# A change to a kernel

A Trainium2 kernel in raw Bass. Each change is traced through the code before it is run; then its result is given, and at the end why.

## The inputs

From the reference program:

~~~python
D_MODEL = 1024
BATCH = 1
SEQ = 512
DEPTH = 2
N_EVEN = (DEPTH + 1) // 2
N_ODD = DEPTH // 2
HEAD_DIM = 64
D_CONV_A = D_MODEL // 2
N_FOX_HEADS = (D_MODEL // 2) // HEAD_DIM
D_FOX = N_FOX_HEADS * HEAD_DIM
SHORT_CONV_WIDTH = 3
CONFORMER_CONV_WIDTH = 31
BLOCK_Q = 128
_FF_RAW = -(-8 * D_MODEL // 3)
D_FF = -(-_FF_RAW // 256) * 256
RMS_EPS = 1e-6
LN_EPS = 1e-5
OFF_GB = 0
OFF_GC = OFF_GB + D_CONV_A
OFF_XA = OFF_GC + D_CONV_A
OFF_Q = OFF_XA + D_CONV_A
OFF_K = OFF_Q + D_FOX
OFF_V = OFF_K + D_FOX
OFF_F = OFF_V + D_FOX
D_IN_EVEN = OFF_F + N_FOX_HEADS
N_A_LAYERS = DEPTH // 2
N_B_LAYERS = DEPTH - N_A_LAYERS
HG_EXPAND = 128
HG_HEADS = D_MODEL // HG_EXPAND
HG_DV = D_MODEL // HG_HEADS
HG_CHUNK = 32
ATT_HEAD_DIM = 64
ATT_Q_HEADS = D_MODEL // ATT_HEAD_DIM
ATT_KV_HEADS = 2
ATT_GROUP = ATT_Q_HEADS // ATT_KV_HEADS
WINDOW = 128
D_FF_2 = 2816
CONV_WIDTH = 3
EPS = 1e-6
F32 = jnp.float32
_drawn_inputs = setup_inputs
def setup_inputs(seed=0):
    out = dict(first_inputs(seed))
    for name, value in second_inputs(seed + 1).items():
        if name != "x":
            out[name + "_2"] = value
    return out
def setup_inputs(seed=0):
    import zlib
    import numpy as np
    out = dict(_drawn_inputs(seed))
    spreads = {}
    factors = {'b_pw1': 4.04,
     'ln_b': 4.315,
     'hg_norm_2': 6.962,
     'hg_lb_logits_2': 8.0,
     'hg_out_norm_2': 8.0,
     'kv_norm_2': 8.0,
     'attn_norm_2': 8.0,
     'attn_sinks_2': 8.0,
     'ffn_norm_2': 5.213,
     'ffn_conv_b_2': 8.0,
     'final_norm_2': 2.837}
    for name, (base, spread) in spreads.items():
        noise = np.random.default_rng([zlib.crc32(name.encode()), seed]).standard_normal(out[name].shape)
        drawn = base * np.exp(spread * noise) if base else spread * noise
        out[name] = __import__('jax').numpy.asarray(drawn.astype(out[name].dtype))
    for name, factor in factors.items():
        out[name] = (out[name] * factor).astype(out[name].dtype)
    return out
~~~

## The kernel

This version passes the check below. Parts that the changes do not touch are left out, as marked.

~~~python
from contextlib import ExitStack
import concourse.bass as bass
from concourse import mybir
F32 = mybir.dt.float32
F32R = mybir.dt.float32r
U32 = mybir.dt.uint32
ALU = mybir.AluOpType
ACT = mybir.ActivationFunctionType
AX_X = mybir.AxisListType.X
P = 128
T = 512
D = 1024
KC = D // P
# ... lines 14 to 20 left out
SHORT_TAPS, LONG_TAPS, FFN_TAPS = 3, 31, 3
RMS_EPS, LN_EPS = 1e-6, 1e-5
LOW_ROW = 32
NEVER = -1e30
LEVELS = (1, 2, 4, 8, 16, 32, 64)
FINE = 6
# ... lines 27 to 40 stand in the diff
HT = T // 2
PAIRS = KC // 2
SLOT_PARTS = (
    ("a_q", 4), ("a_k", 4), ("a_v", 4), ("a_conv", 12), ("a_out", 8), ("a_ffn_in", 2 * FC), ("a_ffn_out", FC),
    ("b_in", 16), ("b_out", 8), ("b_ffn_in", 2 * FC), ("b_ffn_out", FC),
# ... lines 46 to 48 left out
def starts(parts):
    at, out = 0, {}
    for name, n in parts:
        out[name] = at
        at += n
    return out, at
SLOT, N_SLOTS = starts(SLOT_PARTS)
VEC_PARTS = (
    ("mix_pre", 16), ("mix_post", 16), ("ffn_pre", 16), ("ffn_post", 16),
    ("w_forget", KC * FOX_HEADS), ("b_forget", 1), ("short_conv", SHORT_TAPS * 4),
    ("b_pw1", 16), ("w_dw", LONG_TAPS * KC), ("b_dw", KC), ("ln_g", KC), ("ln_b", KC), ("b_pw2", KC),
# ... lines 60 to 63 left out
VEC, N_VEC = starts(VEC_PARTS)
# ... lines 65 to 68 left out
SQ, _ = starts([(s, KC) for s in ORDER])
LATE = ("a_post", "a_fpost", "b_post", "b_fpost", "final")
POSTS = LATE[:4]
ACC, _ = starts([(s, KC - 2 if s == "final" else 3 + 2 * 4 if s in POSTS else KC - 1) for s in STATS])
SUM, _ = starts([(s, 2 if s in POSTS else 1) for s in STATS])
USED, _ = starts([(s, KC) for s in DIRECT])
RS, _ = starts([(s, HG_HEADS if s == "c_head" else 2 if s in POSTS else 1) for s in ORDER])
SPLITS = ("a_pre", "a_gate", "a_fpre", "b_pre", "b_ln", "b_fpre", "c_pre", "c_out", "c_fpre", "d_kv", "d_q", "d_fpre")
HALVED = ("a_fpre", "b_pre", "b_fpre", "c_pre")
SPLIT, _ = starts([(s, 4 if s == "a_gate" else 2 * KC if s in HALVED else KC) for s in SPLITS])
VALUE, _ = starts([("a_gate", 4), ("b_ln", KC), ("c_out", KC)])
TOK, _ = starts([(s, 1) for s in ("a_pre", "c_pre")])
RESID, _ = starts([(s, KC) for s in ("a_mix", "a_ffn", "b_mix", "b_ffn", "c_mix", "c_ffn", "d_mix", "d_ffn")])
MADE_IN = ("a_mix", "a_ffn", "b_mix", "b_ffn")
NORMED, _ = starts([(s, KC) for s in MADE_IN])
MADE, _ = starts([(s, KC + 4) for s in MADE_IN])
OUT_HALF, _ = starts([(s, 3 if "ffn" in s else 2) for s in MADE_IN])
FULL, _ = starts([(s, 3 if s in "ab" else 6) for s in "abcd"])
HID, _ = starts([(s, FC) for s in "abcd"])
CONVG, _ = starts([(s, 2 * FC) for s in "cd"])
BOUNDARY = {
    "a_post": ("a_mix", "mix_post", 0, "a_fpre"), "a_fpost": ("a_ffn", "ffn_post", 0, "b_pre"),
    "b_post": ("b_mix", "mix_post", KC, "b_fpre"), "b_fpost": ("b_ffn", "ffn_post", KC, "c_pre"),
}
# ... lines 93 to 102 stand in the diff
            return where.enter_context(nc.sbuf_tensor(name, shape, dt))
        def sem(name):
            return ctx.enter_context(nc.semaphore(name))
        h = sb("h", [P, KC, T], F32)
# ... lines 107 to 115 left out
        ut = sb("ut", [P, 2, T], F32)
# ... lines 117 to 120 left out
        ident = identity[:, :]
# ... lines 122 to 143 left out
        with ExitStack() as conf:
            by = sb("by", [P, KC, T], F32, conf)
            bshift = sb("bshift", [P, T], F32, conf)
            bsum = sb("bsum", [P, T], F32, conf)
            bmean = sb("bmean", [P, T], F32, conf)
# ... lines 149 to 159 stand in the diff
            with ExitStack() as qk:
                cq = sb("cq", [P, HG_HEADS, T], F32, qk)
                ck = sb("ck", [P, HG_HEADS, T], F32, qk)
            ccat_hi = sb("ccat_hi", [P, KC, T], F32R, hgrn)
# ... lines 164 to 186 left out
        banks = ctx.enter_context(nc.psum_tensor("bank", [P, 8, T], F32))
        bank = [banks[:, i, :] for i in range(8)]
        STAT, TOK_STAT = bank[4], bank[5]
        agc, ay, ac = sq[:, 0, :], sq[:, 1, :], acc[0:FOX_HEADS, :]
        raw_landed = [sem(f"raw_landed{j}") for j in range(RING)]
        hi_ready, w_ready, slot_done = sem("hi_ready"), sem("w_ready"), sem("slot_done")
        x_landed = [sem(f"x_landed{c}") for c in range(KC)]
        gain_landed, vec_landed, consts_landed, mask_landed, dist_landed = (sem(n) for n in (
            "gain_landed", "vec_landed", "consts_landed", "mask_landed", "dist_landed"))
        acc_ready, sum_full, scaled_ready, t2_ready = sem("acc_ready"), sem("sum_full"), sem("scaled_ready"), sem("t2_ready")
        wf_ready = sem("wf_ready")
        consts_made = sem("consts_made")
        sq_ready, sq_used, rs_ln, rs_ready = sem("sq_ready"), sem("sq_used"), sem("rs_ln"), sem("rs_ready")
        ut_ready, uh_ready, u_ready = sem("ut_ready"), sem("uh_ready"), sem("u_ready")
        made_ready, out_half, normed, h_ready, gain_ready = (sem(n) for n in (
            "made_ready", "out_half", "normed", "h_ready", "gain_ready"))
        out_full = sem("out_full")
        gate_ready, ht_ready, hh_ready, hid_ready = sem("gate_ready"), sem("ht_ready"), sem("hh_ready"), sem("hid_ready")
        gconv0_ready, gconv_ready = sem("gconv0_ready"), sem("gconv_ready")
        scaled_out, y_ready, yp_ready, y_stored = (sem(n) for n in ("scaled_out", "y_ready", "yp_ready", "y_stored"))
        a_evac, f_full, f_read, f_exp, f_ln, logf, c_ready = (sem(n) for n in (
            "a_evac", "f_full", "f_read", "f_exp", "f_ln", "logf", "c_ready"))
        gc_evac, gc_ready, z_ready, sconv = sem("gc_evac"), sem("gc_ready"), sem("z_ready"), sem("sconv")
        qk_evac, qkh_ready, qkl_ready, f_evac, c_high, c_low, zeroed, rounded = (sem(n) for n in ("qk_evac", "qkh_ready", "qkl_ready", "f_evac", "c_high", "c_low", "zeroed", "rounded"))
        tok_full, tok_ln, tok_ready = sem("tok_full"), sem("tok_ln"), sem("tok_ready")
        scores_ready, max_ready, exp_ready, inv_ready, p_ready = (sem(n) for n in (
            "scores_ready", "max_ready", "exp_ready", "inv_ready", "p_ready"))
        pt_full, pt_ready, o_ready, oh_ready, ol_ready = (sem(n) for n in (
# ... lines 215 to 220 stand in the diff
            sem(n) for n in ("shift_full", "shift_ready", "b_sums", "b_squares", "mean_full", "mean_ready", "msq_ready",
                             "var_full", "var_ready", "xc_ready", "yn_ready"))
        lb_step, c_evac, c_sig, c_qkf, i_evac, g_evac, g_ready = (sem(n) for n in (
            "lb_step", "c_evac", "c_sig", "c_qkf", "i_evac", "g_evac", "g_ready"))
        level_full, level_kept, coarse_kept, upd, pv_part, far_full, far_kept, co_full, co_evac, cg_mul = (sem(n) for n in (
            "level_full", "level_kept", "coarse_kept", "upd", "pv_part", "far_full", "far_kept", "co_full", "co_evac", "cg_mul"))
        d_kv_evac, d_vt_full, d_kv_ready, dk_low, d_q_evac, dq_high, dq_low = (sem(n) for n in (
            "d_kv_evac", "d_vt_full", "d_kv_ready", "dk_low", "d_q_evac", "dq_high", "dq_low"))
        ds_full, ds_ready, ds_max, ds_m, ds_nm, ds_exp, ds_sink, ds_den, ds_p = (sem(n) for n in (
            "ds_full", "ds_ready", "ds_max", "ds_m", "ds_nm", "ds_exp", "ds_sink", "ds_den", "ds_p"))
        dpt_full, dpt_ready, do_ready, doh_ready, dol_ready = (sem(n) for n in (
            "dpt_full", "dpt_ready", "do_ready", "doh_ready", "dol_ready"))
        def col(name, i=0, n=1):
# ... lines 234 to 239 stand in the diff
            return bank[(0 if "f" in stat else 4) + 2 * half + pair]
        def stat_bank(stat, half):
            return bank[(4 if "f" in stat else 3) + half]
        def rows_of(e):
            return slice(64 * e, 64 * e + 64)
        def halves_of(tile):
            return ((rows_of(0), tile[:, ::3, :]), (rows_of(1), tile[:, 1:3, :]))
        def window_small(c):
            at = 32 * (c % 2)
            return tuple(small[:, at + 8 * i:at + 8 * i + 8] for i in range(4))
        def pre_gain(split, c):
            name, at = {"a_pre": ("mix_pre", 0), "b_pre": ("mix_pre", KC), "c_pre": ("hg_norm", 0), "d_kv": ("kv_norm", 0),
                        "d_q": ("attn_norm", 0), "a_fpre": ("ffn_pre", 0), "b_fpre": ("ffn_pre", KC),
                        "c_fpre": ("ffn_norm_2", 0), "d_fpre": ("ffn_norm_2", KC)}[split]
            return col(name, at + c)
        wf = vec[:, VEC["w_forget"]:VEC["w_forget"] + KC * FOX_HEADS].rearrange("p (k n) -> p k n", k=KC)\
            .unsqueeze(2).to_broadcast([P, KC, P // FOX_HEADS, FOX_HEADS])
        select_raw = ap[:, 2:4, :].rearrange("p a (b n) -> p (a b) n", n=P)
        B_ITEMS = conformer_order()
        def after(eng, s, n):
            if not (isinstance(n, int) and n <= 0):
                eng.wait_ge(s, n)
        def ffn_full(eng, l, n):
            half, c = n // 4, n % 4
            if c < 3:
                eng.wait_ge(out_full, FULL[l] + 3 * half + c + 1)
# ... lines 266 to 272 stand in the diff
            def load(s, j, n):
                sp.dma_start(raw[:, j, :], weights[n]).then_inc(raw_landed[j], 16)
            def load_x(c):
                sp.dma_start(h[:, c, :], x_t[:, c, :]).then_inc(x_landed[c], 16)
            sp.dma_start(vec[:, 0:KC], vectors[:, 0:KC]).then_inc(gain_landed, 16)
# ... lines 278 to 283 left out
            sp.dma_start(vec[:, KC:], vectors[:, KC:]).then_inc(vec_landed, 16)
            load(3, 3, 3)
            sp.dma_start(identity[:, :], squares[:, 0:P]).then_inc(consts_landed, 16)
            sp.dma_start(ap[:, 0, 0:P], squares[:, P:2 * P]).then_inc(consts_landed, 16)
            sp.dma_start(select_raw, select_d).then_inc(consts_landed, 16)
            def loads(a, b):
                with sp.Fori(a // RING, b // RING) as i:
                    for j in range(RING):
                        sp.wait_ge(slot_done, RING * (i - 1) + j + 1)
                        sp.dma_start(raw[:, j, :], weights[bass.ds(RING * i + j, 1)].rearrange("o p n -> p (o n)"))\
                          .then_inc(raw_landed[j], 16)
            def load_next(s):
                sp.wait_ge(slot_done, s - RING + 1)
                load(s, s % RING, s)
# ... lines 298 to 321 stand in the diff
                load_next(s)
            load_taps()
            for c in range(KC):
                for s in (first + RING + 2 * c, first + RING + 2 * c + 1):
                    load_next(s)
                shift_gated(c)
            last = first + RING + 2 * KC
# ... lines 329 to 333 left out
            for c in range(KC):
                if c in POOL_LAST:
                    sp.wait_ge(yp_ready, POOL_LAST.index(c) + 1)
                else:
                    sp.wait_ge(y_ready, DVE_LAST.index(c) + 1)
                sp.dma_start(out_t[:, c, :], m[:, c, :]).then_inc(y_stored, 16)
# ... lines 340 to 358 stand in the diff
                pool.tensor_tensor(m[:, c, :], m[:, c, :], rs[:, :], ALU.mult).then_inc(yp_ready, 1)
        @block.tensor
        def _(pe):
# ... lines 362 to 367 left out
            def chunk(s, i, out, xh, xl, ready=None, ks=range(KC)):
# ... lines 369 to 375 left out
                if ks[-1] == KC - 1:
                    last.then_inc(slot_done, 1)
            def two_chunks(s, outs, xh, xl, ready, ready_hi=None):
                pe.wait_ge(w_ready, s + 2)
                for k in range(KC):
# ... lines 381 to 390 left out
                    for e in range(2):
# ... lines 392 to 394 left out
                        if k == KC - 1:
                            last.then_inc(slot_done, 1)
            def token_major(s, banks, first, final, free=None):
                j = s % RING
                pe.wait_ge(w_ready, s + 1)
                for t in range(TT):
                    if free:
                        free(t)
                    for k in range(2):
                        xs = slice(t * P, (t + 1) * P)
                        kk = 2 * first + k
# ... lines 406 to 408 left out
                last.then_inc(slot_done, 1)
# ... lines 410 to 437 left out
            def post_sums(stat, half):
                to = stat_bank(stat, half)[:, tokens(half)]
# ... lines 440 to 477 left out
            def feed_forward(l):
                s0, s1 = SLOT[f"{l}_ffn_in"], SLOT[f"{l}_ffn_out"]
# ... lines 480 to 513 left out
                def back_halved(n, halves, between=None):
# ... lines 515 to 517 left out
                    for c in range(4):
                        if between and c == 1:
                            between()
                        for kk in range(2):
                            ws = [w[:, j, 512 * kk + P * c:512 * kk + P * (c + 1)] for w in (w_hi, w_lo)]
                            for half in halves:
                                out = half_bank(f"{l}_fpost", half, c // 2)[:, tokens(c % 2)]
                                xh, xl = (x[:, 2 * n + kk, tokens(half)] for x in (hid_hi, hid_lo))
                                first, final = n == 0 and kk == 0 and c % 2 == 0, n == HALF - 1 and kk == 1
# ... lines 527 to 568 left out
            def scores(hd):
                e, c = hd % 2, hd // 2
                for qb in range(TT):
# ... lines 572 to 577 left out
                    pe.matmul(s[:, 0:w], select[:, hd:hd + 1].to_broadcast([P, P]), ac2[:, 0:w], start=False, stop=False)
                    pe.matmul(s[:, qb * P:w], ident_r[:, :], causal[:, :], start=False, stop=True).then_inc(scores_ready, 1)
            def attend(hd, between):
                pe.wait_ge(p_ready, 4 * hd + 4)
                for kt in range(TT):
                    for qb in range(kt, TT):
                        last = pe.transpose(bank[4 + kt][:, qb * P:(qb + 1) * P], ap[:, qb, kt * P:(kt + 1) * P], ident)
# ... lines 585 to 588 left out
                for kt in range(TT):
                    pe.wait_ge(pt_ready, 4 * hd + kt + 1)
                    for half, qbs in FOX_HALVES[kt]:
                        q = slice(qbs[0], qbs[-1] + 1, max(qbs[-1] - qbs[0], 1))
                        o = bank[3][rows_of(half), :].rearrange("p (b n) -> p b n", n=P)[:, q, :]
                        of = apt[:, kt, :].rearrange("p (b n) -> p b n", n=P)[:, q, :]
                        last = pe.matmul(o, av[:, kt, hd * FOX_DIM:(hd + 1) * FOX_DIM], of, start=(kt == 0), stop=(kt == qbs[-1]))
                        if kt == qbs[-1]:
                            last.then_inc(o_ready, 1)
            def conv_slot(n, ks=range(KC)):
# ... lines 599 to 601 left out
                elif n < 3:
                    pe.wait_ge(a_evac, TT)
                elif kind == 0:
                    pe.wait_ge(gc_evac, c)
                elif kind == 1:
# ... lines 607 to 623 left out
                    pe.wait_ge(ol_ready, 4 * (k - 3))
            pe.wait_ge(z_ready, 4)
            halved_out("a_post", "a_out", acat_hi, acat_lo, fox_ready)
            feed_forward("a")
# ... lines 628 to 655 stand in the diff
            pe.wait_ge(b_squares, KC - 2)
            pe.matmul(bank[7][:, :], ones[:, :], acc[:, :], start=True, stop=False)
            pe.wait_ge(xc_ready, KC)
            pe.matmul(STAT[:, :], ones[:, :], by[:, KC - 1, :], start=False, stop=True).then_inc(mean_full, 1)
# ... lines 660 to 667 left out
            def value_slot(n):
                def free(t):
                    if n == 0:
                        pe.wait_ge(c_evac, 2 * KC)
                    elif n == 4:
# ... lines 673 to 693 left out
            for g in range(2):
                for lv in range(N_LEVEL):
# ... lines 696 to 698 left out
                    for e in range(4):
# ... lines 700 to 710 left out
                        for t in range(TT):
# ... lines 712 to 717 left out
                            for at in range(0, P, step):
                                queries = cq[:, hd, t * P + at:t * P + at + step]\
                                    .rearrange("p (b two s) -> p b two s", two=2, s=mm)[:, :, 1, :]
                                to = slice((t * P + at) // 2, (t * P + at + step) // 2)
# ... lines 722 to 807 left out
            def window_values(c):
# ... lines 809 to 812 left out
                for n in range(TT):
                    pe.wait_ge(dpt_ready, 4 * c + n + 1)
                    first = 0 if n else 1
# ... lines 816 to 856 left out
        def _(act):
# ... lines 858 to 908 left out
            def keep(stat, n, src, t):
                _, gain, at, _ = BOUNDARY[stat]
                bias = shifted_gain[:, n:n + 1] if stat == "b_post" else 0.0
# ... lines 912 to 971 left out
            def feed_forward(l, second):
                s0, s1 = SLOT[f"{l}_ffn_in"], SLOT[f"{l}_ffn_out"]
# ... lines 974 to 1030 left out
            act.activation(ac2[:, :], ones[:, 0:1].to_broadcast([P, T]), ACT.Copy, scale=0.0).then_inc(zeroed, 1)
            first_slots(0, "a_pre")
            for n in range(8):
# ... lines 1034 to 1036 left out
                for e in range(2):
                    if n < 4:
                        act.activation(aq[rows_of(e), n, e, :], ut[rows_of(e), n % 2, :], ACT.Copy).then_inc(qkh_ready, 1)
                    else:
                        for to in range(2):
                            act.activation(ak_hi[rows_of(to), n - 4, e, :], ut[rows_of(e), n % 2, :], ACT.Copy).then_inc(qkh_ready, 1)
            act.wait_ge(f_read, 1)
            f8 = slice(0, FOX_HEADS)
# ... lines 1045 to 1048 left out
            act.activation(ap[f8, 1, :], ap[f8, 1, :], ACT.Ln, bias=1.0).then_inc(f_ln, 1)
# ... lines 1050 to 1052 left out
            act.activation(ac2[0:FOX_HEADS, :], ac[:, :], ACT.Copy).then_inc(c_high, 1)
            for n in range(1, 4):
                slot_over(SLOT["a_v"] + n)
            for t in range(TT):
                if t == 0:
                    act.wait_ge(tok_ready, TOK["a_pre"] + 1)
                act.activation(av[:, t, :], bank[t][:, :], ACT.Copy, scale=rs_tok[:, t:t + 1]).then_inc(a_evac, 1)
            nmax, rsum = small[:, 0:8], small[:, 8:16]
            for hd in range(FOX_HEADS):
                for qb in range(TT):
                    w, i = (qb + 1) * P, 4 * (hd % 2) + qb
                    act.wait_ge(max_ready, 4 * hd + qb + 1)
                    after(act, pt_full, 4 * hd)
                    act.activation(ap[:, qb, 0:w], bank[4 + qb][:, 0:w], ACT.Exp, bias=nmax[:, i:i + 1],
# ... lines 1067 to 1074 left out
                for kt in range(TT):
                    act.wait_ge(pt_full, 4 * hd + kt + 1)
                    after(act, o_ready, 2 * hd)
                    act.activation(apt[:, kt, kt * P:T], bank[4 + kt][:, kt * P:T], ACT.Copy).then_inc(pt_ready, 1)
                conv_over(slots[-1])
                act.wait_ge(o_ready, 2 * hd + 2)
                to = acat_hi[rows_of(hd % 2), 4 + hd // 2, :].rearrange("p (b n) -> p b n", n=P)
                found = bank[3][:, :].rearrange("p (b n) -> p b n", n=P)
                for (_, dst), (r, src) in zip(halves_of(to), halves_of(found)):
                    act.activation(dst, src[r], ACT.Copy).then_inc(oh_ready, 1)
# ... lines 1085 to 1088 left out
            def square_made(c):
                act.wait_ge(xc_ready, c + 1)
                if c >= 2:
                    act.wait_ge(b_squares, max(c - 2, 1))
                act.activation(sq[:, c % 2, :], by[:, c, :], ACT.Square).then_inc(sq_ready, 1)
# ... lines 1094 to 1113 stand in the diff
            act.activation(bmean[:, :], STAT[:, :], ACT.Copy, scale=1.0 / D).then_inc(mean_ready, 1)
            act.wait_ge(var_ready, 1)
            root("b_var", src=bvar, scale=1.0, e=1)
            act.preload_act_table_set("silu_and_others")
            for c in range(KC):
# ... lines 1119 to 1121 left out
                for dst, done in ((by_hi[:, c, :], uh_ready), (ut[:, v % 2, :], ut_ready)):
                    act.activation(dst, by[:, c, :], ACT.Silu, bias=col("ln_b", c), scale=col("ln_g", c)).then_inc(done, 1)
# ... lines 1124 to 1132 left out
            for n in range(16):
# ... lines 1134 to 1137 left out
                if n % 2:
                    act.activation(cq[:, c, :], ut[:, c % 2, :], ACT.Sigmoid).then_inc(c_sig, 1)
# ... lines 1140 to 1142 left out
            def value_over(n):
                if n % 4 < 3:
                    slot_over(SLOT["c_i"] + n)
                else:
                    half = slice(512 * (n // 4), 512 * (n // 4) + 512)
                    act.wait_ge(slot_done, SLOT["c_i"] + n + 1)
                    for t in range(TT):
                        act.activation(cv[:, t, half], bank[t][:, :], ACT.Copy, scale=rs_tok[:, t:t + 1]).then_inc(i_evac, 1)
# ... lines 1151 to 1155 left out
            def head_norm(hd):
# ... lines 1157 to 1161 left out
                root("c_head", hd, src, 1.0 / P, to=rs_head)
                high_of("c_out", hd, ccat_hi[:, hd, :])
            def keep_coarse(g, lv):
                mm = LEVELS[lv - 1]
                for e in range(0, 4, 2):
                    act.wait_ge(level_full, 4 * (8 * g + lv) + e + 2)
                    for at in range(0, P, 2 * mm):
                        kept = ca[at:at + mm, e:e + 2, :].rearrange("p e (t q) -> p e t q", q=P)[:, :, :, at + mm:at + 2 * mm]
                        found = banks[at:at + mm, 4 + e:6 + e, 0:T // 2]\
                            .rearrange("p e (t q) -> p e t q", q=P // 2)[:, :, :, at // 2:at // 2 + mm]
                        ins = act.activation(kept, found, ACT.Copy)
                    ins.then_inc(coarse_kept, 1)
# ... lines 1174 to 1278 left out
        def _(dve):
# ... lines 1280 to 1383 left out
            def feed_forward(l, second):
                s0 = SLOT[f"{l}_ffn_in"]
                def at(t, j, i):
# ... lines 1387 to 1491 left out
            dve.scalar_tensor_tensor(out=ap[f8, 2, :], in0=ap[f8, 0, :], scalar=0.0, in1=ap[f8, 1, :],
                                     op0=ALU.min, op1=ALU.subtract).then_inc(logf, 1)
            dve.memset(ap[f8, 3, :], 1.0).then_inc(logf, 1)
            dve.wait_ge(logf, 2)
            dve.tensor_tensor_scan(ac[:, :], ap[f8, 3, :], ap[f8, 2, :], 0.0, ALU.mult, ALU.add).then_inc(c_ready, 1)
# ... lines 1497 to 1499 left out
            dve.tensor_tensor(ac2[LOW_ROW:LOW_ROW + FOX_HEADS, :], ac[:, :], ac2[f8, :].bitcast(F32), ALU.subtract).then_inc(c_low, 1)
# ... lines 1501 to 1503 left out
            for hd in range(FOX_HEADS):
                o4 = 4 * (hd % 2)
                for qb in range(TT):
                    dve.wait_ge(scores_ready, 4 * hd + qb + 1)
                    dve.tensor_reduce(nmax[:, o4 + qb:o4 + qb + 1], bank[4 + qb][:, 0:(qb + 1) * P], AX_X, ALU.max,
# ... lines 1509 to 1516 left out
                for n in range(hd * 12 // 8, (hd + 1) * 12 // 8):
                    c, kind = n // 3, n % 3
                    dve.wait_ge(slot_done, SLOT["a_conv"] + n + 1)
                    if kind == 0:
                        after(dve, z_ready, c)
# ... lines 1522 to 1524 left out
                    if kind == 1:
                        dve.wait_ge(gc_ready, c + 1)
                        after(dve, sconv, 4 * c)
                        dve.tensor_tensor(az[:, SHORT_TAPS - 1:], agc[:, :], bank[1][:, :], ALU.mult).then_inc(z_ready, 1)
                        dve.wait_ge(z_ready, c + 1)
                        after(dve, ut_ready, VALUE["a_gate"] + c if c else 0)
                        for i, tap in enumerate((2, 1, 0)):
                            w = col("short_conv", tap * 4 + c)
                            if i == 0:
                                ins = dve.tensor_scalar(ay[:, :], az[:, tap:tap + T], w, None, ALU.mult)
                            else:
                                dve.wait_ge(sconv, 4 * c + i)
                                ins = dve.scalar_tensor_tensor(out=ay[:, :], in0=az[:, tap:tap + T], scalar=w,
                                                               in1=ay[:, :], op0=ALU.mult, op1=ALU.add)
                            ins.then_inc(sconv, 1)
# ... lines 1540 to 1549 left out
                for i, ((_, h_), (_, l_), (r, src)) in enumerate(zip(halves_of(hi), halves_of(lo), halves_of(found))):
                    dve.wait_ge(oh_ready, 2 * hd + i + 1)
                    dve.tensor_tensor(l_, src[r], h_.bitcast(F32), ALU.subtract).then_inc(ol_ready, 1)
            halved_out("a_post", "a_out")
# ... lines 1554 to 1561 stand in the diff
                    dve.wait_ge(b_sums, c - 1)
                first = by[:, 0, :] if c == 1 else bsum[:, :]
                dve.tensor_tensor(bsum[:, :], first, by[:, c, :], ALU.add).then_inc(b_sums, 1)
            def squares_of(c):
                dve.wait_ge(sq_ready, SQ["b_var"] + c + 1)
                if c > 1:
                    dve.wait_ge(b_squares, c - 1)
                dve.tensor_tensor(acc[:, :], sq[:, 0, :] if c == 1 else acc[:, :], sq[:, c % 2, :], ALU.add).then_inc(b_squares, 1)
            def shifted(c):
                if c == 0:
# ... lines 1572 to 1580 stand in the diff
                    after(dve, bz_ready, n // 2 - 1)
# ... lines 1582 to 1598 stand in the diff
                    dve.wait_ge(xc_ready, n)
                    if n >= 2:
                        sums(n - 1)
                    if n >= 3:
# ... lines 1603 to 1606 left out
            dve.scalar_tensor_tensor(out=bvar[:, :], in0=bank[7][:, :], scalar=1.0 / D, in1=bshift[:, :],
                                     op0=ALU.mult, op1=ALU.subtract).then_inc(var_ready, 1)
            dve.wait_ge(mean_ready, 1)
            def centred(c):
                dve.wait_ge(xc_ready, c + 1)
                dve.tensor_tensor(by[:, c, :], by[:, c, :], bmean[:, :], ALU.subtract).then_inc(xc_ready, 1)
# ... lines 1613 to 1615 left out
            for c in range(KC + 2):
                if c < KC:
                    dve.wait_ge(xc_ready, KC + c + 1)
                    dve.tensor_tensor(by[:, c, :], by[:, c, :], rs[:, :], ALU.mult).then_inc(yn_ready, 1)
# ... lines 1620 to 1626 left out
            l0, l1, e0, e1 = col("lb_logits", 0, KC), col("lb_logits", KC, KC), small[:, 16:24], small[:, 24:32]
# ... lines 1628 to 1630 left out
            dve.tensor_tensor(e0, l0, top, ALU.subtract).then_inc(lb_step, 1)
            dve.tensor_tensor(e1, l1, top, ALU.subtract).then_inc(lb_step, 1)
            dve.wait_ge(lb_step, 4)
            dve.tensor_tensor(top, e0, e1, ALU.add).then_inc(lb_step, 1)
# ... lines 1635 to 1639 left out
            dve.tensor_scalar(rest, lb, -1.0, 1.0, ALU.mult, ALU.add).then_inc(lb_step, 1)
            dve.wait_ge(lb_step, 8)
            dve.wait_ge(rs_ready, RS["c_pre"] + 1)
            for n in range(17):
                if n < 16:
                    c = n // 2
                    dve.wait_ge(slot_done, SLOT["c_fq"] + n + 1)
                    if n % 2 and c >= 2:
                        dve.wait_ge(c_qkf, 3 * (c - 1))
                    dve.tensor_tensor(ut[:, c % 2, :] if n % 2 else cf[:, c, :], bank[n % 4][:, :], rs[:, :], ALU.mult)\
# ... lines 1650 to 1859 left out
    before = 0 if lv <= 1 else 2 + 6 * (lv - 2)
    return per_group * g + before + (pair + 1 if lv == 1 else 3 * pair + 2)
def kernel(**inputs):
# ... lines 1863 to 1895 left out
    vectors = np.concatenate([
# ... lines 1897 to 1905 left out
    squares = np.concatenate([np.eye(P), np.where(colm <= row, 0.0, NEVER),
# ... lines 1907 to 1918 left out
    for name, v in arrays.items():
        arrays[name] = v = np.ascontiguousarray(v)
        args.append(nc.dram_tensor(f"{name}_dram", v.shape, mybir.dt.from_np(v.dtype), kind="ExternalInput").ap())
    args.append(nc.dram_tensor("out_dram", (P, KC, T), F32, kind="ExternalOutput").ap())
# ... lines 1923 to 1926 left out
~~~

## The check

Each version is built for the chip and then run in the instruction-level simulator with its race detector on. The run must end, and the outputs must be finite and agree with the reference within bounds. A version can fail by a data race, a semaphore race, a deadlock, NaN or inf, wrong values, a read of memory that it has not written, or a refusal by the build. The simulator fills memory that was never written with NaN and refuses most reads of bytes that still belong to an earlier tile. The race detector takes semaphore waits and drains, with what follows from them, as order. Queue order serves between TensorE's matmuls and transposes, except in the row-tile case below; on another engine it does not order a compute instruction's write after an earlier compute instruction's read, whatever the distance. It also counts as data races, when nothing orders them, two engines on one PSUM bank and 32-partition quadrant, reads included; two matmuls from different row tiles of one tiling mode into one bank and quadrant; and two Pool instructions in which different Q7 cores both read or both write the same 16 partitions, the cores being counted from each operand's start partition. A wait on an engine's compute instruction covers its earlier compute instructions. Most reads of SBUF or PSUM bytes last written under another tensor's name are refused, padding included.

## Change 1, to the kernel above

~~~diff
--- before.py
+++ after.py
@@ -27,14 +27,23 @@
 RING = 4
 AHEAD = 3
 HALF = FC // 2
-SHIFTS = 4
-GROUPS = P // 32
-STEPS = (LONG_TAPS + SHIFTS - 1) // SHIFTS
-REACH = T + SHIFTS * (STEPS - 1)
-PADDED = REACH + SHIFTS
+PHASES = 4
+SHIFTS = 16
+CHANNELS = P // SHIFTS
+GROUPS = P // CHANNELS
+TAPS = SHIFTS - PHASES
+STEPS = 3
+COLS = T // PHASES
+LEAD = 32
+LAGS = SHIFTS // PHASES
+REACH = COLS + (STEPS - 1) * TAPS // PHASES
+LONG = REACH + LAGS - 1
+FIRST = LEAD - LONG_TAPS + 1 + PHASES - 1
+WINDOW_TAPS = (STEPS - 1) * TAPS + PHASES
 CONV_RING = 3
-CONV_LAG = 2
-LANDED = 16 * SHIFTS
+CONV_LAG = 3
+TILES = P // 32
+LANDED = 16 * LAGS
 DVE_LAST, POOL_LAST = (0, 1, 3, 4, 6), (2, 5, 7)
 FIRST_TAPS = 3
 DVE_SLOTS = 2
@@ -93,10 +102,15 @@
 def conformer_order():
     items = []
     for c in range(KC):
-        items += [("slot", 2 * c), ("slot", 2 * c + 1), ("gated", c)]
+        items.append(("slot", 2 * c))
+        if c > CONV_LAG:
+            items.append(("spread", c - CONV_LAG - 1))
+        items += [("slot", 2 * c + 1), ("gated", c)]
         if c >= CONV_LAG:
             items.append(("conv", c - CONV_LAG))
-    return items + [("conv", c) for c in range(KC - CONV_LAG, KC)]
+    for c in range(KC - CONV_LAG, KC - 1):
+        items += [("conv", c), ("spread", c - 1)]
+    return items + [("spread", KC - 2), ("conv", KC - 1), ("spread", KC - 1)]
 def build(nc, weights, vectors, squares, select_d, masks_d, x_t, out_t):
     with ExitStack() as ctx:
         def sb(name, shape, dt, where=ctx):
@@ -149,11 +163,14 @@
             bvar = sb("bvar", [P, T], F32, conf)
             by_hi = sb("by_hi", [P, KC, T], F32R, conf)
             with ExitStack() as gated:
-                bz = sb("bz", [P, CONV_RING, PADDED], F32, gated)
+                bz = sb("bz", [P, 2, PHASES, LONG], F32, gated)
                 bz4 = sb("bz4", [P, CONV_RING, GROUPS, REACH], F32, gated)
-                bw = sb("bw", [P, CONV_RING, GROUPS * STEPS, 32], F32, gated)
-                bwv = sb("bwv", [P, GROUPS * STEPS, KC], F32, gated)
-                eye = sb("eye", [P, 32], F32, gated)
+                bw = sb("bw", [P, CONV_RING, GROUPS, STEPS, 32], F32, gated)
+                bwv = sb("bwv", [P, GROUPS, WINDOW_TAPS, KC], F32, gated)
+                same = sb("same", [P, LAGS + 1, CHANNELS], F32, gated)
+                shift_of = sb("shift_of", [P, SHIFTS], F32, gated)
+                band = sb("band", [P, PHASES], F32, gated)
+                tap_mask = sb("tap_mask", [P, CHANNELS, PHASES], F32, gated)
                 ba = sb("ba", [P, 2, 2, T], F32, gated)
             by_lo = sb("by_lo", [P, KC, T], F32R, conf)
         with ExitStack() as hgrn:
@@ -215,6 +232,7 @@
             "pt_full", "pt_ready", "o_ready", "oh_ready", "ol_ready"))
         b_evac, b_sig, bz_ready, taps_zeroed, taps_landed, bw_ready, conv_full, conv_made = (sem(n) for n in (
             "b_evac", "b_sig", "bz_ready", "taps_zeroed", "taps_landed", "bw_ready", "conv_full", "conv_made"))
+        mask_step, y_kept, spread_full = sem("mask_step"), sem("y_kept"), sem("spread_full")
         bz_kept = sem("bz_kept")
         bz4_landed = [sem(f"bz4_landed{j}") for j in range(CONV_RING)]
         shift_full, shift_ready, b_sums, b_squares, mean_full, mean_ready, msq_ready, var_full, var_ready, xc_ready, yn_ready = (
@@ -234,6 +252,10 @@
             return vec[:, VEC[name] + i:VEC[name] + i + n]
         def window_bank(n, e):
             return bank[4 + 2 * e + n // 2][:, 2 * WINDOW * (n % 2):2 * WINDOW * (n % 2 + 1)]
+        def by_phase(x):
+            return x.rearrange("p (j r) -> p r j", r=PHASES)
+        def phase_bank():
+            return bank[7][:, :].rearrange("p (r j) -> p r j", r=PHASES)
         def tokens(half):
             return slice(HT * half, HT * half + HT)
         def half_bank(stat, half, pair):
@@ -266,7 +288,7 @@
             else:
                 eng.wait_ge(slot_done, SLOT[f"{l}_ffn_out"] + HALF * (half + 1))
             return bank[4 * (1 - half) + c]
-        gated_dram = nc.dram_tensor("gated_dram", (CONV_RING, P, PADDED), F32).ap()
+        gated_dram = nc.dram_tensor("gated_dram", (CONV_RING, GROUPS, CHANNELS * PHASES, LONG), F32).ap()
         block = ctx.enter_context(nc.Block())
         @block.sync
         def _(sp):
@@ -298,24 +320,22 @@
             def load_taps():
                 sp.wait_ge(taps_zeroed, 1)
                 for i in range(SHIFTS):
-                    to = slice(32 * i, 32 * i + 32)
-                    sp.dma_start(eye[to, :], squares[0:32, 0:32]).then_inc(taps_landed, 16)
-                    for g in range(GROUPS):
-                        first = VEC["w_dw"] + i * KC
-                        steps = (LONG_TAPS - 1 - i) // SHIFTS + 1
-                        of = vectors[32 * g:32 * g + 32, VEC["w_dw"]:VEC["w_dw"] + LONG_TAPS * KC]\
-                            .rearrange("p (t c) -> p t c", c=KC)[:, i::SHIFTS, :]
-                        sp.dma_start(bwv[to, g * STEPS:g * STEPS + steps, :], of).then_inc(taps_landed, 16)
+                    a, r = i // PHASES, i % PHASES
+                    k0, k1 = max(0, FIRST - i), min(WINDOW_TAPS, LONG_TAPS + FIRST - i)
+                    tap = i + k0 - FIRST
+                    of = vectors[:, VEC["w_dw"] + tap * KC:VEC["w_dw"] + (tap + k1 - k0) * KC].rearrange("(g c) n -> c g n", c=CHANNELS)
+                    to = bwv[32 * a + r:32 * a + 32:PHASES, :, k0:k1, :].rearrange("c g k n -> c g (k n)")
+                    sp.dma_start(to, of).then_inc(taps_landed, 16)
             def shift_gated(c):
                 b = c % CONV_RING
                 sp.wait_ge(bz_ready, c + 1)
+                sp.dma_start(gated_dram[b].rearrange("g (c r) j -> (g c) r j", r=PHASES), bz[:, c % 2, :, :]).then_inc(bz_kept, 16)
+                sp.wait_ge(bz_kept, 16 * (c + 1))
                 if c >= CONV_RING:
-                    sp.wait_ge(conv_full, GROUPS * (c - CONV_RING + 1))
-                sp.dma_start(gated_dram[b], bz[:, b, :]).then_inc(bz_kept, 16)
-                sp.wait_ge(bz_kept, 16 * (c + 1))
-                for i in range(SHIFTS):
-                    of = gated_dram[b].rearrange("(g p) t -> p g t", p=32)[:, :, i:i + REACH]
-                    sp.dma_start(bz4[32 * i:32 * i + 32, b, :, :], of).then_inc(bz4_landed[b], 16)
+                    sp.wait_ge(conv_full, TILES * (c - CONV_RING + 1))
+                for a in range(LAGS):
+                    of = gated_dram[b].rearrange("g m j -> m g j")[:, :, a:a + REACH]
+                    sp.dma_start(bz4[32 * a:32 * a + 32, b, :, :], of).then_inc(bz4_landed[b], 16)
             first = SLOT["b_in"]
             loads(RING, first - first % RING)
             for s in range(first - first % RING, first + RING):
@@ -340,19 +360,8 @@
             sp.wait_ge(y_stored, 16 * KC)
         @block.gpsimd
         def _(pool):
-            def tap_blocks(c):
-                b = c % CONV_RING
-                if c >= CONV_RING:
-                    pool.wait_ge(conv_full, GROUPS * (c - CONV_RING + 1))
-                rows = bwv[:, :, c:c + 1].to_broadcast([P, GROUPS * STEPS, 32])
-                cols = eye[:, :].unsqueeze(1).to_broadcast([P, GROUPS * STEPS, 32])
-                pool.tensor_tensor(bw[:, b, :, :], rows, cols, ALU.mult).then_inc(bw_ready, 1)
             pool.wait_ge(slot_done, SLOT["b_in"])
-            pool.memset(bwv[:, :, :], 0.0).then_inc(taps_zeroed, 1)
-            pool.wait_ge(taps_landed, 16 * SHIFTS * (GROUPS + 1))
-            pool.wait_ge(slot_done, SLOT["b_in"] + 4)
-            for c in range(KC):
-                tap_blocks(c)
+            pool.memset(bwv[:, :, :, :], 0.0).then_inc(taps_zeroed, 1)
             pool.wait_ge(rs_ready, RS["final"] + 1)
             for c in POOL_LAST:
                 pool.wait_ge(scaled_out, c + 1)
@@ -628,28 +637,41 @@
             halved_in("a_fpost", SLOT["b_in"])
             def depthwise(c):
                 b = c % CONV_RING
-                out = bank[5 + b]
+                out = bank[5 + c % 2]
                 pe.wait_ge(bw_ready, c + 1)
                 pe.wait_ge(bz4_landed[b], LANDED * (c // CONV_RING + 1))
-                if c == CONV_RING:
+                after(pe, y_kept, c - 1)
+                for i in range(GROUPS // TILES):
+                    for q in range(STEPS):
+                        at = q * TAPS // PHASES
+                        for g in range(TILES):
+                            last = pe.matmul(out[32 * g:32 * g + 32, i * COLS:(i + 1) * COLS], bw[:, b, TILES * i + g, q, :],
+                                             bz4[:, b, TILES * i + g, at:at + COLS], start=(q == 0), stop=(q == STEPS - 1))
+                            if q == STEPS - 1 and i == GROUPS // TILES - 1:
+                                last.then_inc(conv_full, 1)
+            def spread(c):
+                pe.wait_ge(y_kept, c + 1)
+                if c == 1:
                     pe.wait_ge(conv_made, 1)
-                elif c > CONV_RING:
-                    pe.wait_ge(xc_ready, c - CONV_RING + 1)
-                for q in range(STEPS):
-                    for g in range(GROUPS):
-                        last = pe.matmul(out[32 * g:32 * g + 32, :], bw[:, b, g * STEPS + q, :],
-                                         bz4[:, b, g, SHIFTS * q:SHIFTS * q + T], start=(q == 0), stop=(q == STEPS - 1))
-                        if q == STEPS - 1:
-                            last.then_inc(conv_full, 1)
+                elif c > 1:
+                    pe.wait_ge(xc_ready, c)
+                for r in range(PHASES):
+                    for i in range(GROUPS // TILES):
+                        last = pe.matmul(bank[7][32 * i:32 * i + 32, r * COLS:(r + 1) * COLS], ident[:, PHASES - 1 - r::PHASES],
+                                         ut[:, c % 2, i * COLS:(i + 1) * COLS], start=True, stop=True)
+                        if r == PHASES - 1:
+                            last.then_inc(spread_full, 1)
             for what, n in B_ITEMS:
                 if what == "slot" and n >= 4:
                     pe.wait_ge(b_evac, n - 3)
                     chunk(SLOT["b_in"] + n, 0, bank[n % 4][:, :], u_hi, u_lo)
-                    if n == 2 * CONV_LAG + 3:
+                    if n == 2 * CONV_LAG + 4:
                         pe.wait_ge(conv_made, 1)
                         pe.matmul(STAT[:, :], ones[:, :], by[:, 0, :], start=True, stop=True).then_inc(shift_full, 1)
                 elif what == "conv":
                     depthwise(n)
+                elif what == "spread":
+                    spread(n)
             pe.wait_ge(shift_ready, 1)
             pe.wait_ge(b_sums, KC - 2)
             pe.matmul(STAT[:, :], ones[:, :], bsum[:, :], start=True, stop=False)
@@ -1094,20 +1116,23 @@
             for what, n in B_ITEMS:
                 if what == "slot" and n >= 3:
                     slot_over(SLOT["b_in"] + n)
-                    c = n // 2 - CONV_LAG - 1
-                    if n % 2 == 0 and c >= 1:
-                        square_made(c - 1)
                 elif what == "gated":
                     act.wait_ge(b_evac, 2 * n + 2)
                     act.activation(ba[:, n % 2, 1, :], ba[:, n % 2, 1, :], ACT.Sigmoid, bias=col("b_pw1", KC + n)).then_inc(b_sig, 1)
-                elif what == "conv" and n == 0:
-                    act.wait_ge(conv_full, GROUPS)
-                    act.activation(by[:, 0, :], bank[5][:, :], ACT.Identity, bias=col("b_dw", 0)).then_inc(conv_made, 1)
-                elif what == "conv" and n == 1:
+                elif what == "conv":
+                    act.wait_ge(conv_full, TILES * (n + 1))
+                    after(act, spread_full, TILES * (n - 1))
+                    act.activation(ut[:, n % 2, :], bank[5 + n % 2][:, :], ACT.Copy).then_inc(y_kept, 1)
+                elif what == "spread" and n == 0:
+                    act.wait_ge(spread_full, TILES)
+                    act.activation(by_phase(by[:, 0, :]), phase_bank(), ACT.Identity, bias=col("b_dw", 0)).then_inc(conv_made, 1)
+                elif what == "spread" and n == 1:
                     act.wait_ge(shift_full, 1)
                     act.activation(bshift[:, :], STAT[:, :], ACT.Copy, scale=1.0 / P).then_inc(shift_ready, 1)
+                elif what == "spread" and n < KC - 1:
+                    square_made(n - 2)
             log_table()
-            for c in range(KC - CONV_LAG - 2, KC):
+            for c in range(KC - 3, KC):
                 square_made(c)
             act.wait_ge(mean_full, 1)
             act.activation(bshift[:, :], STAT[:, :], ACT.Square, scale=1.0 / D).then_inc(msq_ready, 1)
@@ -1554,8 +1579,20 @@
             feed_forward("a", None)
             halved_ffn_out("a")
             dve.tensor_tensor(shifted_gain[:, :], col("mix_post", KC, KC), col("b_pw2", 0, KC), ALU.mult).then_inc(gain_ready, 1)
-            dve.memset(bz[:, :, 0:LONG_TAPS - 1], 0.0)
-            dve.memset(bz[:, :, LONG_TAPS - 1 + T:], 0.0)
+            dve.memset(bz[:, :, :, 0:LEAD // PHASES], 0.0)
+            dve.memset(bz[:, :, :, LEAD // PHASES + COLS:], 0.0)
+            spots = ident.rearrange("p (a c r) -> p a c r", a=LAGS, r=PHASES)
+            dve.tensor_reduce(same[:, 0:LAGS, :], spots, AX_X, ALU.add).then_inc(mask_step, 1)
+            dve.tensor_reduce(shift_of[:, :].rearrange("p (a r) -> p a r", r=PHASES), spots.rearrange("p a c r -> p a r c"),
+                              AX_X, ALU.add).then_inc(mask_step, 1)
+            dve.wait_ge(mask_step, 2)
+            dve.tensor_reduce(same[:, LAGS, :], same[:, 0:LAGS, :].rearrange("p a c -> p c a"), AX_X, ALU.add).then_inc(mask_step, 1)
+            for r in range(PHASES):
+                s0 = PHASES - 1 - r
+                dve.tensor_reduce(band[:, r:r + 1], shift_of[:, s0:s0 + TAPS], AX_X, ALU.add).then_inc(mask_step, 1)
+            dve.wait_ge(mask_step, 3 + PHASES)
+            dve.tensor_tensor(tap_mask[:, :, :], same[:, LAGS, :].unsqueeze(2).to_broadcast([P, CHANNELS, PHASES]),
+                              band[:, :].unsqueeze(1).to_broadcast([P, CHANNELS, PHASES]), ALU.mult).then_inc(mask_step, 1)
             dve.wait_ge(rs_ready, RS["b_pre"] + 1)
             def sums(c):
                 if c > 1:
@@ -1572,9 +1609,22 @@
                     dve.wait_ge(shift_ready, 1)
                     dve.tensor_tensor(by[:, 0, :], by[:, 0, :], bshift[:, :], ALU.subtract).then_inc(xc_ready, 1)
                     return
-                dve.wait_ge(conv_full, GROUPS * (c + 1))
-                dve.scalar_tensor_tensor(out=by[:, c, :], in0=bank[5 + c % CONV_RING][:, :], scalar=col("b_dw", c),
-                                         in1=bshift[:, :], op0=ALU.add, op1=ALU.subtract).then_inc(xc_ready, 1)
+                dve.wait_ge(spread_full, TILES * (c + 1))
+                dve.scalar_tensor_tensor(out=by_phase(by[:, c, :]), in0=phase_bank(), scalar=col("b_dw", c),
+                                         in1=by_phase(bshift[:, :]), op0=ALU.add, op1=ALU.subtract).then_inc(xc_ready, 1)
+            def tap_blocks(c):
+                b = c % CONV_RING
+                if c == 0:
+                    dve.wait_ge(taps_landed, 16 * SHIFTS)
+                    dve.wait_ge(mask_step, 4 + PHASES)
+                if c >= CONV_RING:
+                    dve.wait_ge(conv_full, TILES * (c - CONV_RING + 1))
+                for q in range(STEPS):
+                    full = [P, GROUPS, CHANNELS, PHASES]
+                    ins = dve.tensor_tensor(bw[:, b, :, q, :].rearrange("p g (c r) -> p g c r", r=PHASES),
+                                            bwv[:, :, TAPS * q:TAPS * q + PHASES, c].unsqueeze(2).to_broadcast(full),
+                                            tap_mask[:, :, :].unsqueeze(1).to_broadcast(full), ALU.mult)
+                ins.then_inc(bw_ready, 1)
             for what, n in B_ITEMS:
                 if what == "slot":
                     dve.wait_ge(slot_done, SLOT["b_in"] + n + 1)
@@ -1582,17 +1632,23 @@
                     dve.tensor_tensor(ba[:, n // 2 % 2, n % 2, :], bank[n % 4][:, :], rs[:, :], ALU.mult).then_inc(b_evac, 1)
                     if n % 2 == 0 and n:
                         low_over(SLOT["b_in"] + n)
+                    if n % 2 == 0 and n >= 4:
+                        tap_blocks(n // 2 - 2)
                 elif what == "gated":
-                    if n >= CONV_RING:
-                        dve.wait_ge(bz_kept, 16 * (n - CONV_RING + 1))
+                    if n >= 2:
+                        dve.wait_ge(bz_kept, 16 * (n - 1))
                     dve.wait_ge(b_evac, 2 * n + 1)
                     dve.wait_ge(b_sig, n + 1)
-                    dve.scalar_tensor_tensor(out=bz[:, n % CONV_RING, LONG_TAPS - 1:LONG_TAPS - 1 + T], in0=ba[:, n % 2, 0, :],
-                                             scalar=col("b_pw1", n), in1=ba[:, n % 2, 1, :], op0=ALU.add, op1=ALU.mult)\
+                    to = bz[:, n % 2, :, LEAD // PHASES:LEAD // PHASES + COLS].rearrange("p r j -> p j r")
+                    value, gate = (ba[:, n % 2, i, :].rearrange("p (j r) -> p j r", r=PHASES) for i in range(2))
+                    dve.scalar_tensor_tensor(out=to, in0=value, scalar=col("b_pw1", n), in1=gate, op0=ALU.add, op1=ALU.mult)\
                        .then_inc(bz_ready, 1)
                     if n:
                         low_over(SLOT["b_in"] + 2 * n + 1)
-                elif n >= 1:
+                    if n == KC - 1:
+                        tap_blocks(KC - 2)
+                        tap_blocks(KC - 1)
+                elif what == "spread" and n >= 1:
                     if n == 1:
                         shifted(0)
                     shifted(n)
~~~

### Trace

1. Hunks in order.
 - Constants: `PHASES=4`, `SHIFTS=16`, `CHANNELS=8`, `GROUPS=16`, `TAPS=12`, `STEPS=3`, `COLS=128`, `LEAD=32`, `LAGS=4`, `REACH=134`, `LONG=137`, `FIRST=5`, `WINDOW_TAPS=28`, `CONV_LAG=3`, `TILES=4`, `LANDED=64`.
 - `conformer_order`: new `spread` items, conv lag 3.
 - SBUF: `bz` has two slots, `bz4`, `bw` and `bwv` are reshaped, masks `same`, `shift_of`, `band`, `tap_mask` are new, `eye` is gone.
 - Semaphores `mask_step`, `y_kept`, `spread_full`; helpers `by_phase`, `phase_bank` (bank 7); `gated_dram` reshaped, three slots.
 - SP: `load_taps`, and `shift_gated` with its waits reordered.
 - Pool: tap blocks removed, memset of `bwv` kept.
 - PE: `depthwise` in banks 5 and 6, `spread` in bank 7, shift matmul at slot 10.
 - ACT: evacuation into `ut`, phase read, `square_made` moved.
 - DVE: masks, `shifted`, `tap_blocks`, gated write by phase.

2. Item order: slots 0 to 5 with gated 0 to 2; slot6, slot7, gated3, conv0; slot8, spread0, slot9, gated4, conv1; slot10, spread1, slot11, gated5, conv2; slot12, spread2, slot13, gated6, conv3; slot14, spread3, slot15, gated7, conv4; conv5, spread4, conv6, spread5, spread6, conv7, spread7.

3. Is the arithmetic right? Row 32a+4c+r of `bz4` at column j holds padded time 4j+i, with i=4a+r. Step q starts at column 3q, giving time 4j+12q+i. Output row (c', r') uses k=12q+r', whose tap is i+12q+r'-5. The output time is therefore 4j+3-r'. `band` keeps i+r' in 3..14, so the taps are -2..9, 10..21 and 22..33, each of 0..30 once; the rest are zero through `k0`, `k1` and the memset. For i=15, k1=21 and the last tap is 30. `tap_mask` is one only where the channels agree.

4. Does `spread` undo the layout? Column block i, row 32g+4c+r' is channel 32i+8g+c. `ident[:, PHASES - 1 - r::PHASES]` picks r'=3-r, so it writes channel 8g+c of quadrant i at phase r. `phase_bank` and `by_phase` agree with that. Values are right.

5. Tap DMA shapes: the destination is 8 partitions by 16 groups by (k1-k0)*8 values, and the source is the same. Only the leading destination dimension steps partitions, by 4; the later ones stay inside a row, which is what the Trainium skill's DMA page asks. `taps_landed` reaches 16*16=256, the value DVE waits for.

6. Masks: two reduces give `mask_step` 2, awaited; the third gives 3; four bands give 7=3+PHASES, awaited; the product gives 8=4+PHASES, awaited in `tap_blocks(0)`. Each read follows a wait. `tap_blocks` operands have three free dimensions, 16 by 8 by 4, with zero strides on inputs only.

7. PE and ACT on banks 5 and 6: `depthwise(c)` waits `y_kept` c-1, which is the evacuation of c-2. ACT rewrites `ut[n % 2]` after `spread_full` 4(n-1), the spread of n-2. Each conv increments `conv_full` 4 times (i=3, q=2, g=0..3), and each spread adds 4 (r=3, i=0..3). These close.

8. Bank 7: spread 1 waits `conv_made`; spread c waits `xc_ready` c, reached when `shifted(c - 1)` has read it. After the loop PE reuses bank 7 for `acc`. It first waits `b_sums` 6, set by `sums(6)`, which DVE issues after `shifted(7)`; that wait covers the read.

9. Could `tap_blocks` deadlock? Slots 4, 6, 8, 10, 12, 14 make blocks 0 to 5, gated7 makes 6 and 7. Block 3 needs conv0, already before slot8 on PE. Block 7 needs `conv_full` 20, conv4; that needs block 4 (slot12) and `y_kept` 3, both earlier. PE's spread3 needs `xc_ready` 3 from spread2. No cycle. ACT squares 0 to 4 sit at spreads 2 to 6, then 5, 6 and 7 follow. Lines of the DVE squares are left out, but the printed condition for them starts at `n >= 3`.

10. Space: the `gated` set was 6528+25920+12288+1024+128+8192=54080 bytes per partition. It is now 4384+25728+18432+14336+160+64+16+128+8192=71440. The total cannot be formed, because most allocations are left out.

11. `bz` slots: gated n waits `bz_kept` 16(n-1), the store of n-2, which used the same slot. This closes.

12. `gated_dram` slots: the removed order was wait `conv_full`, then store. The new order is `sp.dma_start(gated_dram[b].rearrange(...), bz[...])`, then `bz_kept`, then `sp.wait_ge(conv_full, TILES * (c - CONV_RING + 1))`. For c=3 the store writes `gated_dram[0]`, which the four DMAs of c=0 read into `bz4`. Does anything order those reads before this store?
 - Those reads increment `bz4_landed[0]`. Only PE's `depthwise(0)` waits for it, at 64.
 - Before the store SP waits `bz_ready` 4. DVE's gated3 follows slot7, hence PE's slot7. On PE conv0 comes after slot7.
 - `load_next` at c=3 waits for slots 6 and 7, again before conv0.
 - DVE's `tap_blocks(1)` at slot6 waits on no conv. `bz_kept` 16 to 48 counts stores, not reads into `bz4`.
 - The `conv_full` 4 wait that would cover conv0 now stands after the store.

13. Do later trips differ? c=4 writes slot 1, read for c=1. SP has passed `conv_full` 4 (conv0), and PE's slot9 comes after conv0 and spread0, while conv1 follows slot9. At c=7 SP holds `conv_full` 16 (conv3) and slot15 is done; the readers of c=4 are awaited only by conv4, after slot15. So all of c=3..7 are one conv short.

14. Does sharing the SP queue close it? The Trainium skill's DMA page says nothing orders DMAs across the 16 engines and gives the completion semaphore as the ordering. The load and store also split differently (32 partitions against 128). The `bz4` write itself stays guarded, since its `conv_full` wait still precedes it. In practice the reads end long before the store, so values would probably survive, but the order is missing.

15. Values, PSUM order, semaphore counts and progress close. What remains is the DRAM write after read on `gated_dram[c % 3]`, first met at c=3 and present by the program's order on every schedule. Space stays open but unshown. The forecast is a data race reported between the store of `gated_dram[0]` for c=3 and the `bz4` loads of c=0.

Verdict before the run: it fails with a data race (chance of passing: 17 in 100).

### Result

The version passed the check.

## Why change 1 passed

A near version deadlocked:

~~~text
DeadlockException: Deadlock detected!
simulate(): machine quiescent with 49 timeline(s) still parked — deadlock:
  core 0 I-10978: parked on SemWait { wait: SyncWait { sync_type: semaphore, id: 191, ant_name: Some("spread_full"), wait_mode: sem_ge_imm, wait_value: Some(4), wait_reg: None }, receive_overhead_ns: 8 }
  core 0 I-13486: parked on SemWait { wait: SyncWait { sync_type: semaphore, id: 182, ant_name: Some("b_sig"), wait_mode: sem_ge_imm, wait_value: Some(1), wait_reg: None }, receive_overhead_ns: 7 }
[cut]
~~~

From that version to this one:

~~~diff
--- before.py
+++ after.py
@@ -1124,11 +1124,11 @@
                     after(act, spread_full, TILES * (n - 1))
                     act.activation(ut[:, n % 2, :], bank[5 + n % 2][:, :], ACT.Copy).then_inc(y_kept, 1)
-                elif n == 0:
+                elif what == "spread" and n == 0:
                     act.wait_ge(spread_full, TILES)
                     act.activation(by_phase(by[:, 0, :]), phase_bank(), ACT.Identity, bias=col("b_dw", 0)).then_inc(conv_made, 1)
-                elif n == 1:
+                elif what == "spread" and n == 1:
                     act.wait_ge(shift_full, 1)
                     act.activation(bshift[:, :], STAT[:, :], ACT.Copy, scale=1.0 / P).then_inc(shift_ready, 1)
-                elif n < KC - 1:
+                elif what == "spread" and n < KC - 1:
                     square_made(n - 2)
             log_table()
~~~

The place easiest to break is ACT's dispatch over `B_ITEMS`. Slots 0, 1 and 2 fail `what == "slot" and n >= 3` and must do nothing. `elif what == "spread" and n == 0:` keeps slot 0 out, and the same test in the next two branches keeps slots 1 and 2 out.

In the near version, `elif n == 0:` caught the first item, slot 0. ACT then waited `spread_full` 4 before the sigmoid of gated 0. The message shows a wait on `spread_full` 4 and one on `b_sig` 1. The latter is likely DVE's `dve.wait_ge(b_sig, n + 1)`. Without gated 0 there is no `bz_ready`, no conv and no spread.

The reuse of `gated_dram` is ordered too. SP issues the four loads of c=0, then the store of c=1, and stops at `sp.wait_ge(bz_kept, 16 * (c + 1))` for 32. That store is on the same queue as the loads and is awaited in full, so the loads are likely covered that way before store 3.

By the Trainium skill's DMA page, dimensions of 32 and 128 both give k=16, and each engine's strongly ordered increment follows its earlier writes. The loads have therefore landed. This order on a chip is not run.

The trace in hindsight. Step 12 went wrong at "`bz_kept` 16 to 48 counts stores, not reads into `bz4`". It assumed that a wait proves only the DMA that increments its semaphore. But `shift_gated(1)` waits `bz_kept` 32, the full count of the store of c=1, which SP issued on the same queue after the loads of c=0.

Step 13 repeats the error for c=4 to 7: each `gated_dram` slot's readers precede a later store that SP has awaited. Step 14 used the DMA page's general warning without its strongly ordered increment. Its remark that load and store "split differently (32 partitions against 128)" holds for the rows each engine gets, but it does not matter here, since both shapes give k=16 and so use the same 16 engines. Its queue-order argument ignored the wait in between. Step 15's race falls with these.

Step 9 found no cycle but never ran ACT's `elif` chain for slots 0 to 2, where the near version deadlocked. The space figures, the tap arithmetic and the semaphore counts of the other steps recount correctly.

To carry over. When a DRAM slot is reused through one DMA queue, check whether a full wait on a later DMA of that queue stands before the reuse, and whether that DMA runs on all engines the earlier ones used. When a new item kind joins a dispatch chain, run every kind with its smallest indices through each branch.
